# A change to a kernel

A Trainium2 kernel in raw Bass. Each change is traced through the code before it is run; then its result is given, and at the end why.

## The inputs

From the reference program:

~~~python
D_MODEL = 1024
BATCH = 1
SEQ = 256
DEPTH = 2
RMS_EPS = 1e-6
GLA_HEADS = 4
GLA_KEY_DIM = 64
GLA_VALUE_DIM = 128
GLA_GATE_RANK = 16
GLA_GATE_NORMALIZER = 16.0
GLA_CHUNK = 64
LRU_WIDTH = 512
LRU_BLOCKS = 8
LRU_CONV_WIDTH = 4
LRU_C = 8.0
DIL_PATTERNS = ((128, 1), (512, 4), (2048, 16))
N_PATTERNS = 3
DIL_HEADS = 4
DIL_HEAD_DIM = 128
ATTN_BLOCK = 128
ROPE_THETA = 500000.0
ROPE_DIMS = DIL_HEAD_DIM // 4
N_BRANCHES = 3
BRANCH_WIDTH = 512
N_EXPERTS = 16
N_GROUPS = 4
EXPERTS_PER_GROUP = N_EXPERTS // N_GROUPS
TOPK_GROUPS = 1
TOP_K = 2
EXPERT_FF = 512
MOE_BLOCK = 256
IN_SPLITS = (GLA_HEADS * GLA_KEY_DIM, GLA_HEADS * GLA_KEY_DIM, GLA_HEADS * GLA_VALUE_DIM,
             GLA_HEADS * GLA_VALUE_DIM, GLA_GATE_RANK, LRU_WIDTH, LRU_WIDTH,
             3 * N_PATTERNS * DIL_HEADS * DIL_HEAD_DIM, N_BRANCHES * D_MODEL)
IN_COLS = sum(IN_SPLITS)
kernel_name = 'hybrid_gla_rglru_dilated_moe'
~~~

The reference program's inputs, by name, type and shape:

~~~text
x: float32 [1, 256, 1024]
positions: int32 [1, 256]
norm1_gain: float32 [2, 1024]
w_in: float32 [2, 1024, 10256]
gla_gate_up: float32 [2, 16, 256]
gla_gate_bias: float32 [2, 256]
gla_out_gain: float32 [2, 128]
lru_conv_w: float32 [2, 4, 512]
lru_conv_b: float32 [2, 512]
lru_w_a: float32 [2, 8, 64, 64]
lru_b_a: float32 [2, 512]
lru_w_x: float32 [2, 8, 64, 64]
lru_b_x: float32 [2, 512]
lru_lambda: float32 [2, 512]
q_norm_gain: float32 [2, 128]
k_norm_gain: float32 [2, 128]
w_branch: float32 [2, 3, 512, 1024]
w_out: float32 [2, 1024, 1024]
norm2_gain: float32 [2, 1024]
router_w: float32 [1024, 16]
router_b: float32 [16]
w_gate: float32 [2, 16, 1024, 512]
w_up: float32 [2, 16, 1024, 512]
w_down: float32 [2, 16, 512, 1024]
~~~

## The kernel

This version passes the check below. Parts that the changes do not touch are left out, as marked.

~~~python
from contextlib import ExitStack
import numpy as np
import concourse.bass as bass
from concourse import mybir
F32 = mybir.dt.float32
F32R = mybir.dt.float32r
I32 = mybir.dt.int32
ALU = mybir.AluOpType
ACT = mybir.ActivationFunctionType
AX = mybir.AxisListType
P = 128
D = 1024
# ... lines 13 to 20 left out
WC = W // P
# ... lines 22 to 27 left out
NE, NG, FF = 16, 4, 512
FC = FF // P
CAP = 64
PAIRS = NE // 2
NPASS = T // CAP
UNIT = 4096
BLK = 1024
RING = 9
MIX_RING = 3
BASE = 1
C_QK, C_VA, C_OG, C_LOW = 0, 512, 1024, 1536
C_XB = C_LOW + RANK
C_YB = C_XB + W
C_Q = C_YB + W
C_K = C_Q + NPAT * 512
C_V = C_K + NPAT * 512
C_G = C_V + NPAT * 512
TIME_MAJOR = {C_VA} | {a + 512 * p for a in (C_Q, C_K, C_V, C_G, C_G + NPAT * 512) for p in range(NPAT)}
MIXER_UNITS = ([("in", C_VA), ("in", C_QK), ("in", C_XB), ("in", C_YB), ("in", C_OG)]
               + [("in", C_Q + 512 * p) for p in range(NPAT)]
               + [("in", C_K + 512 * p) for p in range(NPAT)]
               + [("in", C_V + 512 * p) for p in range(NPAT)]
               + [("in", C_G), ("branch", 0), ("in", C_G + 512),
                  ("in", C_G + 1024), ("branch", 1), ("in", C_G + 1536),
                  ("in", C_G + 2048), ("in", C_G + 2560), ("branch", 2),
                  ("out", 0), ("out", 1)])
# ... lines 54 to 61 stand in the diff
             ("g", 2, 0), ("g", 2, 1), ("p", 2, 0), ("p", 2, 1))
J_OUT = J_G + len(GATE_JOBS)
J_NORM2 = J_OUT + NT
JOBS = J_NORM2 + NT
STEPS = NH * NT
PIECES = 4
PIECE = UNIT // PIECES
PLAN = [(J_VA + k, k, n) for k in range(J_G - J_VA) for n in range(PIECES)]
for _i, (_kind, _n, _half) in enumerate(GATE_JOBS):
    if _kind == "g":
        _k = MIXER_UNITS.index(("in", C_G + 512 * (2 * _n + _half)))
        PLAN += [(J_G + _i, _k, n) for n in range(PIECES)]
    else:
        _k = MIXER_UNITS.index(("branch", _n))
        PLAN += [(J_G + _i, _k, 2 * _half + n) for n in range(2)]
# ... lines 77 to 81 left out
def pieces_used(i):
    return sum(n != last_piece(PLAN[n][0]) for n in range(min(i + 1, len(PLAN) - PIECES)))
def columns(widths):
    out, at = {}, 0
# ... lines 86 to 90 left out
CONST, NCONST = columns([
    ("ident", P), ("freq", ROPE), ("eps", 1), ("mean", 1), ("ones", P), ("before", P), ("gla_mask", P),
    ("band", NPAT * T), ("iota", T + CAP), ("caps", NPASS), ("key4", NG), ("key16", NE),
# ... lines 94 to 99 left out
def build(nc, x, positions, const, par, gain1, gain2, w_mix, w_gate, w_up, w_down, out):
    with ExitStack() as ctx:
        def sb(name, shape, dt=F32):
            return ctx.enter_context(nc.sbuf_tensor(name, shape, dt))
        class Signal:
            def __init__(self, name, per, base=0):
                self.sem = ctx.enter_context(nc.semaphore(name))
                self.per = per
                self.base = base
            def at(self, l, k):
                return l * self.per + k + self.base
        def sem(name):
            return ctx.enter_context(nc.semaphore(name))
        ring = sb("ring", [P, MIX_RING, UNIT])
# ... lines 114 to 116 left out
        ring_down = sb("ring_down", [P, len(DOWN), UNIT])
        with nc.sbuf_tensor("br_hi", [P, 2, BLK], F32R) as br_hi, nc.sbuf_tensor("br_lo", [P, 2, BLK], F32R) as br_lo:
            pass
        ring_up = sb("ring_up", [P, UNIT])
        with nc.sbuf_tensor("below_sel", [P, 2 * BLK], F32), nc.sbuf_tensor("sel", [P, NT, 4 * CAP], F32R) as sel, \
# ... lines 122 to 130 left out
        with nc.sbuf_tensor("hT_hi", [P, DC, T], F32R) as hT_hi, nc.sbuf_tensor("hT_lo", [P, DC, T], F32R) as hT_lo:
            pass
        ring_odd = sb("ring_odd", [P, UNIT])
# ... lines 134 to 147 left out
        slotp = [ctx.enter_context(nc.psum_tensor(f"slot{i}", [P, 1024], F32)) for i in range(2)]
# ... lines 149 to 163 left out
        def slot_mem(slot):
            if slot in EARLY_ODD[:2]:
                return blk(8 + 4 * EARLY_ODD.index(slot), 4)
            if slot == EARLY_ODD[2]:
                return ring_odd[:, :]
            if slot == UP[1]:
                return ring_up[:, :]
            return ring_down[:, DOWN.index(slot), :] if slot in DOWN else ring[:, slot, :]
# ... lines 172 to 200 left out
        hTs = blk(4, width=FC * P)
        rank2 = blk(5, off=736, width=NE * NT).rearrange("p (e t) -> p e t", e=NE)
        gw2 = blk(5, off=768, width=NE * NT).rearrange("p (e t) -> p e t", e=NE)
        gslot = blk(5, off=800, width=2)
        def rt(i, n=NT * NE):
            return blk(5, off=32 * i, width=n)
        ss, sd, rinv = small[:, 0:2], small[:, 2:4], small[:, 4:6]
        etot = small[:, 6:14]
        asum, arinv = small[:, 14:22], small[:, 30:38]
        grinv = small[:, 85:93]
        asd = (small[:, 22:30], small[:, 76:84])
        amax, anegm, aden, arden = (small[:, 38 + i:39 + i] for i in range(4))
        posf = small[:, 42:44]
        spz, sps, sp2, spp, sp_neg, sp_pos = (small[:, 44 + 4 * i:48 + 4 * i] for i in range(6))
        total_pairs = small[0:1, 68:69]
        npass = small[0:1, 69:70]
# ... lines 217 to 222 stand in the diff
        gain1_in = sem("gain1_in")
        par_in, gain2_in = sem("par_in"), sem("gain2_in")
        setup_step, setup_act, rope_ready = sem("setup_step"), sem("setup_act"), sem("rope_ready")
        pairs_known = sem("pairs_known")
        job_done = Signal("job_done", JOBS)
        hi_ready, lo_ready = Signal("hi_ready", len(PLAN)), Signal("lo_ready", len(PLAN))
        piece_used = Signal("piece_used", pieces_used(len(PLAN) - 1))
        br_hi_ready, br_lo_ready = Signal("br_hi_ready", 3), Signal("br_lo_ready", 3)
        mgT_ps = Signal("mgT_ps", 2)
        mg_hi_ready, mg_lo_ready = Signal("mg_hi_ready", 2), Signal("mg_lo_ready", 2)
        hT_hi_ready = Signal("hT_hi_ready", NT)
        taken = [Signal(f"taken{i}", JOBS // 2, BASE) for i in range(2)]
        dve_step = Signal("dve_step", 85)
        rms_sq, rms_sd = Signal("rms_sq", 2 * NT), Signal("rms_sd", 2 * NT)
        xn_ready, rinv_ready = Signal("xn_ready", NT), Signal("rinv_ready", NT)
        tr_half, hT_half = Signal("tr_half", NT), Signal("hT_half", NT)
        rw_ready, parts_ps, parts_sb = Signal("rw_ready", 1), Signal("parts_ps", NT), Signal("parts_sb", NT)
        zero_one_ready, group_known = sem("zero_one_ready"), Signal("group_known", 1)
        low_ps, low_sb, z_ps = Signal("low_ps", 1), Signal("low_sb", 1), Signal("z_ps", 1)
        z_abs, decay_exp, decay_ln = Signal("z_abs", 1), Signal("decay_exp", 1), Signal("decay_ln", 1)
        cum_ready, exps_ready, gqk_ready = Signal("cum_ready", 1), Signal("exps_ready", 1), Signal("gqk_ready", 1)
        gsc_ps, gsc_sb = Signal("gsc_ps", 1), Signal("gsc_sb", 1)
        kdT_ps, kdT_sb = Signal("kdT_ps", 1), Signal("kdT_sb", 1)
        kv_ps, state_ready = Signal("kv_ps", 1), Signal("state_ready", 1)
        go_ps, go_sq, gmean_ps, grms = Signal("go_ps", 1), Signal("go_sq", 1), Signal("gmean_ps", 1), Signal("grms", 1)
        gdiag_ready, grinv_ps = Signal("gdiag_ready", 1), Signal("grinv_ps", 1)
        brA_ready = Signal("brA_ready", 1)
        lam_abs, lam_exp, lam_ready = Signal("lam_abs", 1), Signal("lam_exp", 1), Signal("lam_ready", 1)
        pad_ready, xc_ready = Signal("pad_ready", 1), Signal("xc_ready", 1)
        lru_ps, lru_sig, lru_at = Signal("lru_ps", 2), Signal("lru_sig", 2), Signal("lru_at", 1)
        lru_m, lru_sqrt, brB_ready = Signal("lru_m", 1), Signal("lru_sqrt", 1), Signal("brB_ready", 1)
        att_sq, att_sd, att_in = Signal("att_sq", 6), Signal("att_sd", 6), Signal("att_in", 6)
        attT_ps, attT_sb = Signal("attT_ps", 6), Signal("attT_sb", 6)
        sc_ps, sc_sb, sc_max, sc_exp, prob_ready = (Signal(n, STEPS) for n in
                                                    ("sc_ps", "sc_sb", "sc_max", "sc_exp", "prob_ready"))
        probT_ps, probT_sb, ao_ps, ao_sb = (Signal(n, STEPS) for n in ("probT_ps", "probT_sb", "ao_ps", "ao_sb"))
        merged_ready = Signal("merged_ready", 4)
        logit_ps, rt_max, rt_exp = Signal("logit_ps", 1), Signal("rt_max", 1), Signal("rt_exp", 1)
        member_ready, rank_ps, count_ps = (Signal(n, 1) for n in ("member_ready", "rank_ps", "count_ps"))
# ... lines 262 to 267 stand in the diff
        x_add = [sem(f"x_add{t}") for t in range(NT)]
        slot_done = (gate_ps, gate_ps, gu_ps, gu_ps, y_ps, y_ps, gate_ps, gate_ps, gu_ps)
        block = ctx.enter_context(nc.Block())
        settled = sem("settled")
# ... lines 272 to 284 stand in the diff
                return flat.rearrange("p (c n) -> p c n", n=512)
            return flat if kind == "out" or at in TIME_MAJOR else flat.rearrange("p (c n) -> p c n", c=DC)
        def source(i):
            _, k, n = PLAN[i]
            if MIXER_UNITS[k][0] == "branch":
                view = ring[:, k % MIX_RING, :].rearrange("p (c n) -> p c n", c=WC)
                half, n = n // 2, n % 2
                return view[:, 2 * n:2 * n + 2, half * 512:(half + 1) * 512]
            view = in_layout(i, ring[:, k % MIX_RING, :])
            if len(view.shape) == 2:
                return view[:, n * PIECE:(n + 1) * PIECE]
            width = view.shape[2] // PIECES
            return view[:, :, n * width:(n + 1) * width]
        def piece_of(parts, i):
            return in_layout(i, parts[:, i % PIECES, :])
        @block.sync
        def _(sp):
# ... lines 302 to 305 left out
            for l in range(DEPTH):
                def unit_used(k):
                    sp.wait_ge(lo_ready.sem, lo_ready.at(l, unit_pieces(k)))
                def first_gain():
                    sp.wait_ge(gu_ps, start + BASE)
                    settle(sp)
                    sp.dma_start(gain_b, gain1[l]).then_inc(gain1_in, 16)
                def mixer_unit(k):
                    slot = k % MIX_RING
                    if k < MIX_RING:
                        sp.wait_ge(slot_done[slot], start + BASE)
                    else:
                        unit_used(k - MIX_RING)
                    settle(sp)
                    dst = ring[:, slot, :]
                    if k == 0:
                        for n in range(PIECES):
                            sp.dma_start(dst[:, n * PIECE:(n + 1) * PIECE], w_mix[l, 0, :, n * PIECE:(n + 1) * PIECE])\
                                .then_inc(quarter[n], 16)
                            if n == 0:
                                first_gain()
                        return
                    sp.dma_start(dst, w_mix[l, k]).then_inc(loaded[slot], 16)
                for k in range(len(MIXER_UNITS)):
                    mixer_unit(k)
                    if k == 0 and l == 0:
                        sp.dma_start(prm[:, :], par[0]).then_inc(par_in, 16)
                    if k == 1 and l == 0:
                        sp.dma_start(cst[:, NFIRST:], const[:, NFIRST:]).then_inc(more_consts_in, 16)
                    if k == MIX_RING - 1:
# ... lines 336 to 346 stand in the diff
                settle(sp)
                expert_weights(EARLY_ODD[0], start + 1)
                for k in units[:1]:
                    unit_used(k)
                    settle(sp)
                    expert_weights(k % MIX_RING, start)
                sp.wait_ge(mg_lo_ready.sem, mg_lo_ready.at(l, 2))
                settle(sp)
                expert_weights(EARLY_ODD[1], start + 1)
                sp.wait_ge(job_done.sem, job_done.at(l, J_OUT))
                settle(sp)
                expert_weights(UP[1], start)
                for k in units[1:]:
                    unit_used(k)
                    settle(sp)
# ... lines 362 to 369 stand in the diff
                        sp.wait_ge(slot_done[slot], it + BASE)
                        settle(sp)
                        expert_weights(slot, it)
                def refill_early(slots, it):
                    for slot in slots:
# ... lines 375 to 392 stand in the diff
                if l + 1 < DEPTH:
                    sp.dma_start(prm[:, :], par[l + 1]).then_inc(par_in, 16)
                settle(sp)
                end = sp.value_load(pairs_end[0:1, 0:1], min_val=0, max_val=DEPTH * NPASS * PAIRS)
                with sp.If(end > start + PAIRS):
# ... lines 398 to 405 stand in the diff
                settle(sp)
                sp.dma_start(out.rearrange("b (t p) d -> p (b t) d", p=P)[:, t, :], xs[:, t, :]).then_inc(x_out, 16)
            sp.wait_ge(x_out, 16 * NT)
            sp.wait_ge(par_in, 16 * DEPTH)
            sp.wait_ge(gain1_in, 16 * DEPTH)
            sp.wait_ge(gain2_in, 16 * DEPTH)
        @block.tensor
        def _(pe):
            mm = nc.tensor.matmul
            for s in (taken[0].sem, taken[1].sem, *x_add, gate_ps, gu_ps, y_ps, mix_ps):
                pe.sem_inc(s, BASE)
            pe.wait_ge(consts_in, 16)
            def keep_busy(n):
                for _ in range(n):
                    mm(M0[:, 768:768 + P], ident, ident, start=True, stop=True)
            start = 0
            for l in range(DEPTH):
# ... lines 423 to 440 left out
                def router_parts(t):
                    for half in range(2):
# ... lines 443 to 446 left out
                        for cc in range(4 * half, 4 * half + 4):
                            g = cc % 4 * LOW
                            last = mm(M0[g:g + LOW, t * 512:t * 512 + P], rwg[:, cc, :], hT[:, cc, t * P:(t + 1) * P],
                                      start=half == 0, stop=half == 1, skip_group_check=True)
                    last.then_inc(parts_ps.sem, 1)
                def stay_busy(n):
                    for _ in range(n):
                        mm(slotp[1][:, 0:P], ident, ident, start=True, stop=True)
# ... lines 455 to 461 left out
                def channel_major(j, h_hi, h_lo, middle=None):
# ... lines 463 to 466 left out
                    for n, i in enumerate(pieces):
                        parts = parts_of(i, h_hi, h_lo)
                        for m in range(tiles):
                            for cc in range(rows):
                                for k, (w, h) in enumerate(parts):
                                    last = mm(o[:, (n * tiles + m) * T:(n * tiles + m + 1) * T],
# ... lines 473 to 477 left out
                def time_major(j, h_hi=hT_hi, h_lo=hT_lo, between=None):
                    pieces = [i for i in range(len(PLAN)) if PLAN[i][0] == j]
                    o = open_slot(j)
                    for n, i in enumerate(pieces):
                        pe.wait_ge(lo_ready.sem, lo_ready.at(l, i + 1))
                        hi, lo = w_hi[:, i % PIECES, :], w_lo[:, i % PIECES, :]
                        for t in range(NT):
                            if j == J_VA and n == 0:
                                taken_wait(J_NORM1 + t)
                            for cc in range(2):
                                for k, (w, h) in enumerate(((hi, h_hi), (hi, h_lo), (lo, h_hi))):
                                    last = mm(o[:, t * 512:(t + 1) * 512], h[:, 2 * n + cc, t * P:(t + 1) * P],
# ... lines 490 to 511 left out
                for cc in range(DC):
                    for k, part in enumerate((hT_hi, hT_lo)):
                        g = cc % 4 * LOW
                        last = mm(M0[g:g + LOW, 512:512 + T], low[:, cc, :], part[:, cc, :].bitcast(F32),
                                  start=cc < 4 and k == 0, stop=cc >= 4 and k == 1, skip_group_check=True)
# ... lines 517 to 520 left out
                for g in range(2):
                    last = mm(M0[:, g * T:(g + 1) * T], prm[:, a + g * P:a + (g + 1) * P],
# ... lines 523 to 527 left out
                def lru_gates(name, dst):
                    wv = q(name).rearrange("p (c n) -> p c n", c=WC)
                    for cc in range(WC):
                        last = mm(dst[:, cc * T:(cc + 1) * T], wv[:, cc, :], xcv[:, cc, :], start=True, stop=True)
# ... lines 532 to 541 left out
                for hh in range(2):
                    for g in range(2):
                        for t in range(NT):
                            cols = slice(g * T + t * P, g * T + (t + 1) * P)
                            last = mm(M1[:, (hh * 4 + g * 2 + t) * P:(hh * 4 + g * 2 + t + 1) * P],
# ... lines 547 to 555 left out
                settle(pe)
                for n in (0, 2, 1):
                    b = (n % 2) * CH
                    for g in range(2):
                        col = (512 if n % 2 == 0 else 0) + (n // 2 * 2 + g) * P
                        for hh in range(2):
                            kd = kdT[b:b + CH, (g * 2 + n // 2) * P + hh * DK:(g * 2 + n // 2) * P + (hh + 1) * DK]
                            vv = va[b:b + CH, (n // 2) * 512 + (2 * g + hh) * DV:(n // 2) * 512 + (2 * g + hh + 1) * DV]
                            last = mm(M0[hh * DK:(hh + 1) * DK, col:col + DV], kd, vv, start=True, stop=True)
                last.then_inc(kv_ps.sem, 1)
                def gla_out(n):
# ... lines 567 to 572 left out
                    for hh, g, t in units[3 * n - 3:3 * n]:
                        o = M1[:, (hh * 4 + g * 2 + t) * P:(hh * 4 + g * 2 + t + 1) * P]
                        hd = 2 * g + hh
                        last = mm(o, va[:, t * 512 + hd * DV:t * 512 + (hd + 1) * DV],
                                  gsc[:, (hh * 4 + g * 2 + t) * P:(hh * 4 + g * 2 + t + 1) * P],
                                  start=True, stop=False, skip_group_check=True)
                        for c2 in range(2 * t, 2 * t + 2):
                            if c2:
                                last = mm(M1[:, (hh * 4 + g * 2) * P + c2 * CH:(hh * 4 + g * 2) * P + (c2 + 1) * CH],
                                          state[hh * DK:(hh + 1) * DK, (g * 3 + c2 - 1) * DV:(g * 3 + c2) * DV],
                                          q_dec[hh * DK:(hh + 1) * DK, g * T + c2 * CH:g * T + (c2 + 1) * CH],
                                          start=False, stop=c2 == 2 * t + 1, skip_group_check=True)
# ... lines 585 to 589 left out
                for b in range(NT * HG):
                    last = mm(M0[:, b:b + 1], gsq[:, b * P:(b + 1) * P], c("mean"), start=True, stop=True)
# ... lines 592 to 606 left out
                for i in range(2):
                    last = mm(M0[:, i * 512:(i + 1) * 512], ones, gsq[:, i * 512:(i + 1) * 512],
# ... lines 609 to 616 left out
                def att_scores(s):
# ... lines 618 to 625 left out
                    for p in range(NPAT):
                        last = mm(M0[:, p * wide:(p + 1) * wide],
# ... lines 628 to 638 left out
                def att_out(s):
# ... lines 640 to 643 left out
                    for i in range(n):
                        p, kt = i // (t + 1), i % (t + 1)
                        last = mm(M0[:, 896:1024], v_att[p][:, kt * 512 + h * P:kt * 512 + (h + 1) * P],
                                  probT[:, i * P:(i + 1) * P], start=i == 0, stop=i == n - 1, skip_group_check=True)
# ... lines 648 to 675 left out
                def out_product(t, cc, parts):
                    for half in range(2):
                        for k, (w, h) in enumerate(parts):
                            last = mm(slotp[t][:, half * 512:(half + 1) * 512], h[:, cc, t * P:(t + 1) * P],
# ... lines 680 to 684 left out
                for cc in range(WC):
                    parts = parts_of(piece0 + cc, hT_hi, hT_lo)
                    for t in range(NT):
                        if cc == 0:
                            open_slot(J_OUT + t)
                        last = out_product(t, cc, parts)
# ... lines 691 to 703 left out
                for t in range(NT):
                    pe.wait_ge(parts_sb.sem, parts_sb.at(l, t + 1))
                    last = mm(M1[:, 512 + t * NE:512 + (t + 1) * NE], lparts[t], c("fold"), start=True, stop=True)
# ... lines 707 to 716 left out
                mm(M1[:, 0:2 * NE], before_r[:, :], member[:, :], start=True, stop=False, skip_group_check=True)
                mm(M1[:, NE:2 * NE], ones_r[:, :], member[:, 0:NE], start=False, stop=True,
                   skip_group_check=True).then_inc(rank_ps.sem, 1)
                mm(M1[:, 512:512 + NE], ones_r[:, :], member[:, 0:NE], start=True, stop=False, skip_group_check=True)
                mm(M1[:, 512:512 + NE], ones_r[:, :], member[:, NE:2 * NE], start=False, stop=True,
                   skip_group_check=True).then_inc(count_ps.sem, 1)
                stay_busy(3)
                G0, G1 = slotp
                def gather(quad, r, first=False):
                    bank = (r + 1) % 2
                    if r >= 2:
                        pe.wait_ge(xg_sb, 4 * quad + (r - 1))
                    for c2 in range(2):
                        cc = 2 * r + c2
                        o = G0[:, bank * 512 + c2 * 256:bank * 512 + (c2 + 1) * 256]
                        for t in range(NT):
                            for k, part in enumerate((hn_hi, hn_lo)):
                                if first and r == c2 == 0 and t == 1:
                                    done = (hn_hi_ready, hn_lo_ready)[k]
                                    pe.wait_ge(done.sem, done.at(l, NT))
# ... lines 737 to 744 stand in the diff
                    pe.wait_ge(x_add[1], n)
                    for t in range(NT):
                        o = (G1, M1)[t]
                        for half in range(2):
                            for k, part in enumerate((ys_hi, ys_lo)):
                                last = mm(o[:, half * 512:(half + 1) * 512], selT[:, odd, t * P:(t + 1) * P],
                                          part[:, half * 512:(half + 1) * 512], start=k == 0, stop=k == 1)
                        last.then_inc(mix_ps, 1)
                pe.wait_ge(hn_lo_ready.sem, hn_lo_ready.at(l, 1))
                pe.wait_ge(sel_hot, start // 2 + 1)
                for r in range(4):
                    gather(start // 2, r, first=True)
                def next_pairs():
                    pe.wait_ge(pairs_known, l + 1)
# ... lines 759 to 777 stand in the diff
                    pe.wait_ge(h_ready, it + 1)
                    for f in range(FC):
                        last = nc.tensor.transpose(G0[:, f * P:(f + 1) * P], hs[:, f * P:(f + 1) * P], ident)
                    last.then_inc(hT_ps, 1)
                    if not odd:
                        pe.wait_ge(sel_ready, it // 2 + 1)
                        for i in range(2):
                            for t in range(NT):
                                last = nc.tensor.transpose(G0[:, 512 + i * T + t * P:512 + i * T + (t + 1) * P],
                                                           selw[:, t, i * P:(i + 1) * P], ident)
                        last.then_inc(selT_ps, 1)
                    elif not final:
                        pe.wait_ge(sel_hot, it // 2 + 2)
                        pe.wait_ge(selT_sb, it // 2 + 1)
                        gather(it // 2 + 1, 0)
                        pe.wait_ge(hT_sb, it + 1)
# ... lines 794 to 816 stand in the diff
                    pair(it + 1, 1)
                pair(last_two, 0)
                pair(last_two + 1, 1, final=True)
                mix(last_two + 2, 1, last_two // 2 + 1)
                start = end
        @block.scalar
        def _(act):
            A = nc.scalar.activation
            act.dma_start(pos_i[:, :], positions.rearrange("b (t p) -> p (b t)", p=P),
                          allow_slow_non_contiguous=True).then_inc(pos_in, 16)
            act.wait_ge(consts_in, 16)
            start = 0
            for l in range(DEPTH):
                high_parts = [0]
                def split_ahead(j, n):
                    for i in range(high_parts[0], min(last_piece(j) + n + 1, len(PLAN))):
                        _, k, _ = PLAN[i]
                        slot = k % MIX_RING
                        if k == 0:
                            act.wait_ge(quarter[i], 16 * (l + 1))
                        elif all(PLAN[b][1] != k for b in range(i)):
                            act.wait_ge(loaded[slot], arrivals(slot, l, start, k // MIX_RING + 1))
# ... lines 839 to 861 left out
                for t in range(NT):
                    if l == 0:
                        act.wait_ge(x_in[t], 16)
                    else:
                        act.wait_ge(x_add[t], start + BASE)
# ... lines 867 to 944 left out
                def qk_stats(u):
# ... lines 946 to 951 left out
                    for g in range(NT * NH):
                        s = slice(g * DH, (g + 1) * DH)
# ... lines 954 to 977 left out
                for u in range(6):
# ... lines 979 to 982 left out
                    elif j < J_G:
# ... lines 984 to 1068 left out
                settle(act)
                end = act.value_load(pairs_end[0:1, 0:1], min_val=0, max_val=DEPTH * NPASS * PAIRS)
                def pair(it, odd):
                    act.wait_ge(gate_ps, it + 1 + BASE)
                    A(silu_g, M0[:, 0:FF], ACT.Silu).then_inc(silu_ready, 1)
                    act.wait_ge(hT_ps, it + 1)
                    A(hTs, slotp[0][:, 0:FC * P], ACT.Copy).then_inc(hT_sb, 1)
                    act.wait_ge(selT_sb, it // 2 + 1)
                    for half in range(2):
                        s = slice(half * 512, (half + 1) * 512)
                        if half:
                            act.wait_ge(y_ps, it + 1 + BASE)
                        else:
                            act.wait_ge(y_half, it + 1)
                        A(ys_hi[:, s], slotp[1][:, s], ACT.Copy, scale=gslot[:, odd:odd + 1])\
                            .then_inc(y_hi_ready, 1)
                for n in range(PAIRS - 2):
                    pair(start + n, n % 2)
                with act.Fori(start + PAIRS - 2, end, 2) as it:
                    pair(it, 0)
                    pair(it + 1, 1)
                start = end
        @block.vector
        def _(dve):
            v = nc.vector
            setup = [0]
            def first(ins):
# ... lines 1096 to 1098 left out
            first(v.memset(total_pairs, 0.0))
            dve.wait_ge(consts_in, 16)
            dve.wait_ge(pos_in, 16)
            first(v.tensor_copy(posf, pos_i[:, :]))
            for t in range(NT):
                first(v.tensor_scalar(sinb[:, t, :], c("freq"), posf[:, t:t + 1], None, ALU.mult))
            turns = turn_f[:, :].rearrange("p (t r) -> p t r", t=NT)
            first(v.tensor_scalar(turns, sinb[:, :, :], float(np.float32(1 / (2 * np.pi))), None, ALU.mult))
            first(v.tensor_scalar(turns, turns, float(1.5 * 2 ** 23), None, ALU.add))
            first(v.tensor_scalar(turns, turns, float(-1.5 * 2 ** 23), None, ALU.add))
            rest = 2 * np.pi
            for bits in (8, 8, 8, 24):
                scale = 2.0 ** (bits - 1 - np.floor(np.log2(abs(rest))))
                part = np.rint(rest * scale) / scale
                rest -= part
                first(v.scalar_tensor_tensor(out=sinb[:, :, :], in0=turns, scalar=float(-part), in1=sinb[:, :, :],
                                             op0=ALU.mult, op1=ALU.add))
            below_pi = float(np.nextafter(np.float32(np.pi), np.float32(0)))
            first(v.tensor_scalar(sinb[:, :, :], sinb[:, :, :], below_pi, -below_pi, ALU.min, ALU.max))
            first(v.scalar_tensor_tensor(out=cosb[:, :, :], in0=sinb[:, :, :], scalar=-1.0, in1=sinb[:, :, :],
# ... lines 1119 to 1121 left out
            for l in range(DEPTH):
# ... lines 1123 to 1156 left out
                for t in range(NT):
                    dve.wait_ge(hT_hi_ready.sem, hT_hi_ready.at(l, t + 1))
                    s = slice(t * P, (t + 1) * P)
# ... lines 1160 to 1173 left out
                for odd in (15, 13, 11, 9, 7, 5, 3):
                    link(v.scalar_tensor_tensor(out=spp, in0=spp, scalar=1.0 / odd, in1=sp2, op0=ALU.add, op1=ALU.mult))
# ... lines 1176 to 1192 left out
                for n in range(NT * T // CH):
                    s = slice(n * CH, (n + 1) * CH)
# ... lines 1195 to 1233 left out
                for cc in range(WC):
                    s = slice(cc * T, (cc + 1) * T)
# ... lines 1236 to 1312 left out
                def merged_low(half):
                    dve.wait_ge(mg_hi_ready.sem, mg_hi_ready.at(l, half + 1))
                    rows = slice(half * WC, (half + 1) * WC)
# ... lines 1316 to 1364 left out
                    v.tensor_copy(before_r[:, :], c("before")).then_inc(zero_one_ready, 1)
# ... lines 1366 to 1433 left out
                ins = v.tensor_tensor(gsel.rearrange("p (t g) -> p t g", t=NT), key, per_tile(red[4], NG), ALU.is_equal)
# ... lines 1435 to 1451 left out
                def select(it, e=None, base=0):
                    if e is None:
                        e = it // 2 % (PAIRS // 2) * 4
                        base = nc.s_assert_within((it - start) // PAIRS * CAP, 0, T,
                                                  skip_runtime_bounds_check_because="npass is at most T / CAP")
                    hot = sel[:, :, :].rearrange("p t (e s) -> p t e s", e=4)
                    v.tensor_tensor(hot, c("iota")[:, bass.ds(base, CAP)].unsqueeze(1).unsqueeze(1)
                                    .broadcast_to((P, NT, 4, CAP)),
                                    rank2[:, bass.ds(e, 4), :].rearrange("p e t -> p t e").unsqueeze(3)
                                    .broadcast_to((P, NT, 4, CAP)), ALU.is_equal).then_inc(sel_hot, 1)
                    dve.wait_ge(sel_hot, it // 2 + 1)
                    v.tensor_tensor(selw.rearrange("p t (e s) -> p t e s", e=4), hot,
                                    gw2[:, bass.ds(e, 4), :].rearrange("p e t -> p t e").unsqueeze(3)
                                    .broadcast_to((P, NT, 4, CAP)), ALU.mult).then_inc(sel_ready, 1)
                def take_gather(quad, r):
                    dve.wait_ge(xg_ps, 4 * quad + r + 1)
                    bank = (r + 1) % 2
                    v.tensor_tensor(xgT[:, 2 * r:2 * r + 2, :],
                                    slotp[0][:, bank * 512:(bank + 1) * 512].rearrange("p (c s) -> p c s", c=2),
                                    g2[:, 2 * r:2 * r + 2].unsqueeze(2).broadcast_to((P, 2, 4 * CAP)), ALU.mult)\
# ... lines 1472 to 1480 left out
                link(v.scalar_tensor_tensor(out=total_pairs, in0=npass, scalar=float(PAIRS), in1=total_pairs,
# ... lines 1482 to 1485 left out
                settle(dve)
                last_two = dve.value_load(pairs_end[0:1, 1:2], min_val=0, max_val=DEPTH * NPASS * PAIRS)
                end = dve.value_load(pairs_end[0:1, 0:1], min_val=0, max_val=DEPTH * NPASS * PAIRS)
# ... lines 1489 to 1495 left out
                def pair(it, odd, first=False, final=False, n=None):
                    dve.wait_ge(silu_ready, it + 1)
                    dve.wait_ge(gu_ps, it + 1 + BASE)
                    v.tensor_tensor(hs, silu_g, M0[:, FF:2 * FF], ALU.mult).then_inc(h_ready, 1)
                    if not first:
                        add_mix(it)
                    if not odd:
                        dve.wait_ge(selT_ps, it // 2 + 1)
                        wT = slotp[0][:, 512:1024].rearrange("p (i t) -> p i t", i=2)
                        v.tensor_scalar(selT[:, :, :], wT, 0.0, None, ALU.is_gt)
                        v.tensor_reduce(gslot, wT, AX.X, ALU.add).then_inc(selT_sb, 1)
                        if not final:
                            select(it + 2, 2 * n + 4) if n is not None else select(it + 2)
                    elif not final:
                        for r in (0, 1):
                            take_gather(it // 2 + 1, r)
                    dve.wait_ge(selT_sb, it // 2 + 1)
                    for half in range(2):
                        s = slice(half * 512, (half + 1) * 512)
                        dve.wait_ge(y_hi_ready, 2 * it + half + 1)
                        v.scalar_tensor_tensor(out=ys_lo[:, s], in0=slotp[1][:, s], scalar=gslot[:, odd:odd + 1],
                                               in1=ys_hi[:, s], op0=ALU.mult, op1=ALU.subtract)\
                            .then_inc(y_lo_ready, 1)
                    if odd and not final:
                        for r in (2, 3):
                            take_gather(it // 2 + 1, r)
                pair(start, 0, first=True, n=0)
                pair(start + 1, 1, n=1)
                pair(start + 2, 0, n=2)
                pair(start + 3, 1, n=3)
                with dve.Fori(start + 4, last_two, 2) as it:
                    pair(it, 0)
                    pair(it + 1, 1)
                pair(last_two, 0, final=True)
                pair(last_two + 1, 1, final=True)
# ... lines 1531 to 1535 left out
def constants(router_w, router_b):
# ... lines 1537 to 1550 left out
    put("iota", 1 + np.arange(T + CAP)[None, :])
    put("caps", (CAP * np.arange(NPASS))[None, :])
# ... lines 1553 to 1596 left out
def mixer_weights(a):
    k = np.zeros((DEPTH, len(MIXER_UNITS), P, UNIT), np.float32)
    for l in range(DEPTH):
        for u, (kind, at) in enumerate(MIXER_UNITS):
            w = {"in": lambda: a["w_in"][l][:, at:at + 512], "branch": lambda: a["w_branch"][l, at],
                 "out": lambda: a["w_out"][l][at * 512:(at + 1) * 512]}[kind]()
            k[l, u] = w.reshape(-1, P, w.shape[1]).transpose(1, 0, 2).reshape(P, UNIT)
    return k
def kernel(**inputs):
    import concourse.bacc as _bacc
    from concourse.bass_utils import run_bass_kernel_spmd as _run
    a = {name: np.ascontiguousarray(v) for name, v in inputs.items()}
# ... lines 1609 to 1615 left out
    for name in ("w_gate", "w_up", "w_down"):
        rows = a[name].shape[2] // P
        arrays[name] = np.ascontiguousarray(a[name].reshape(DEPTH, NE, rows, P, -1).transpose(0, 1, 3, 2, 4))\
            .reshape(DEPTH, NE, P, UNIT)
    nc = _bacc.Bacc("TRN2", target_bir_lowering=False, num_devices=1, dynamic_dma_scratch_size=2048)
    args = [nc.dram_tensor(f"in_{n}", v.shape, mybir.dt.from_np(v.dtype), kind="ExternalInput").ap()
            for n, v in arrays.items()]
    out = nc.dram_tensor("out_x", a["x"].shape, F32, kind="ExternalOutput").ap()
    build(nc, *args, out)
    r = _run(nc, [{f"in_{n}": v for n, v in arrays.items()}], core_ids=[0])
    return r.results[0]["out_x"]
~~~

## The check

Each version is built for the chip and then run in the instruction-level simulator with its race detector on. The run must end, and the outputs must be finite and agree with the reference within bounds. A version can fail by a data race, a semaphore race, a deadlock, NaN or inf, wrong values, a read of memory that it has not written, or a refusal by the build. The simulator fills memory that was never written with NaN and refuses most reads of bytes that still belong to an earlier tile. The race detector takes semaphore waits and drains, with what follows from them, as order. Queue order serves between TensorE's matmuls and transposes, except in the row-tile case below; on another engine it does not order a compute instruction's write after an earlier compute instruction's read, whatever the distance. It also counts as data races, when nothing orders them, two engines on one PSUM bank and 32-partition quadrant, reads included; two matmuls from different row tiles of one tiling mode into one bank and quadrant; and two Pool instructions in which different Q7 cores both read or both write the same 16 partitions, the cores being counted from each operand's start partition. A wait on an engine's compute instruction covers its earlier compute instructions. Most reads of SBUF or PSUM bytes last written under another tensor's name are refused, padding included.

## Change 1, to the kernel above

~~~diff
--- before.py
+++ after.py
@@ -54,8 +54,12 @@
 MIX_USES = [len(MIXER_UNITS[s::MIX_RING]) if s < MIX_RING else 0 for s in range(RING)]
 MIX_USES[0] -= 1
 GATE, UP, DOWN = (0, 1), (2, 3), (4, 5)
-EARLY, EARLY_ODD, LATE = (0, 1, 2), (6, 7, 8), (3, 4, 5)
+EARLY, EARLY_ODD, LATE = (0, 1, 2), (6, 7, 8), (3,)
 EXPERT_SLOTS = ((GATE, UP), ((6, 7), (8, 3)))
+FILL_PARTS = {0: {2: 4}, 1: {2: 4}, 2: {2: 2}, 3: {1: 2, 2: 2}, 6: {3: 2}, 7: {3: 2}, 8: {3: 2}}
+def more_parts(slot, layers, k=PAIRS):
+    fills = FILL_PARTS.get(slot, {})
+    return 16 * (layers * sum(n - 1 for n in fills.values()) + sum(n - 1 for pair, n in fills.items() if pair <= k))
 J_NORM1, J_VA, J_QK, J_XB, J_YB, J_OG, J_Q, J_K, J_V, J_G = 0, 2, 3, 4, 5, 6, 7, 10, 13, 16
 GATE_JOBS = (("g", 0, 0), ("p", 0, 0), ("g", 0, 1), ("p", 0, 1),
              ("g", 1, 0), ("p", 1, 0), ("g", 1, 1), ("p", 1, 1),
@@ -217,6 +221,7 @@
         cmp4 = small[0:1, 70:74]
         mxc = small[0:1, 74:75]
         loaded = [sem(f"loaded{s}") for s in range(RING)]
+        tail_loaded = [sem(f"tail_loaded{i}") for i in range(len(DOWN))]
         consts_in, more_consts_in, pos_in, x_out = sem("consts_in"), sem("more_consts_in"), sem("pos_in"), sem("x_out")
         x_in = [sem(f"x_in{t}") for t in range(NT)]
         quarter = [sem(f"quarter{n}") for n in range(PIECES)]
@@ -262,6 +267,7 @@
         hn_hi_ready, hn_lo_ready = Signal("hn_hi_ready", NT), Signal("hn_lo_ready", NT)
         sel_ready, sel_hot, xg_ps, xg_sb = sem("sel_ready"), sem("sel_hot"), sem("xg_ps"), sem("xg_sb")
         gate_ps, gu_ps, silu_ready, h_ready = sem("gate_ps"), sem("gu_ps"), sem("silu_ready"), sem("h_ready")
+        gate_part, up_part, y_part = Signal("gate_part", 4), Signal("up_part", 2), Signal("y_part", 2)
         hT_ps, hT_sb, selT_ps, selT_sb = sem("hT_ps"), sem("hT_sb"), sem("selT_ps"), sem("selT_sb")
         y_half, y_ps, y_hi_ready, y_lo_ready = sem("y_half"), sem("y_ps"), sem("y_hi_ready"), sem("y_lo_ready")
         mix_ps = sem("mix_ps")
@@ -272,13 +278,14 @@
         def settle(eng):
             eng.sem_inc(settled, 1)
         def arrivals(slot, l, start, k):
-            return 16 * (l * MIX_USES[slot] + k - (slot == 0)) + start * (8 if slot in EARLY else 16)
-        def expert_arrivals(slot, l, it):
+            return 16 * (l * MIX_USES[slot] + k - (slot == 0)) + start * 8 + more_parts(slot, l, 0)
+        def expert_arrivals(slot, l, it, k):
+            more = more_parts(slot, l, k)
             if slot in EARLY:
-                return 16 * (l + 1) * MIX_USES[slot] + 8 * it + 16
+                return 16 * (l + 1) * MIX_USES[slot] + 8 * it + 16 + more
             if slot in EARLY_ODD:
-                return 8 * it + 8
-            return 16 * (l + 1) * MIX_USES[slot] + 16 * (it + 1)
+                return 8 * it + 8 + more
+            return 16 * (it + 1) + more
         def in_layout(i, flat):
             kind, at = MIXER_UNITS[PLAN[i][1]]
             if kind == "branch":
@@ -336,11 +343,15 @@
                         sp.wait_ge(x_add[NT - 1], start + BASE)
                         settle(sp)
                         sp.dma_start(g2[:, :], gain2[l]).then_inc(gain2_in, 16)
-                def expert_weights(slot, it):
+                def expert_weights(slot, it, n=0, parts=1):
                     w = (w_gate, w_up, w_down, w_gate, w_up)[slot // 2]
                     e = 2 * (it % PAIRS) + slot % 2
                     src = w[l:l + 1, bass.ds(e, 1)].rearrange("o e p n -> p (o e n)")
-                    sp.dma_start(slot_mem(slot), src).then_inc(loaded[slot], 16)
+                    s = slice(n * UNIT // parts, (n + 1) * UNIT // parts)
+                    sp.dma_start(slot_mem(slot)[:, s], src[:, s])                        .then_inc(tail_loaded[slot - DOWN[0]] if slot in DOWN and n else loaded[slot], 16)
+                def down_weights(it, n):
+                    for slot in DOWN:
+                        expert_weights(slot, it, n, 2)
                 units = range(len(MIXER_UNITS) - MIX_RING, len(MIXER_UNITS))
                 sp.wait_ge(br_lo_ready.sem, br_lo_ready.at(l, 3))
                 sp.wait_ge(ao_sb.sem, ao_sb.at(l, STEPS))
@@ -362,8 +373,8 @@
                     expert_weights(k % MIX_RING, start)
                 sp.wait_ge(job_done.sem, job_done.at(l, J_OUT + NT))
                 settle(sp)
-                for slot in DOWN:
-                    expert_weights(slot, start)
+                down_weights(start, 0)
+                down_weights(start, 1)
                 expert_weights(EARLY_ODD[2], start + 1)
                 def refill(slots, it):
                     for slot in slots:
@@ -375,18 +386,54 @@
                         sp.wait_ge(slot_done[slot], it - 1 + BASE)
                         settle(sp)
                         expert_weights(slot, it)
+                def refill_down(it):
+                    sp.wait_ge(y_ps, it + BASE)
+                    settle(sp)
+                    down_weights(it, 0)
+                    down_weights(it, 1)
                 def pair(it, early_next):
-                    refill(LATE[:1], it)
+                    refill(LATE, it)
                     refill_early(early_next[:1], it + 1)
-                    refill(LATE[1:], it)
+                    refill_down(it)
                     refill_early(early_next[1:], it + 1)
-                refill_early(EARLY, start + 2)
-                refill(LATE, start + 1)
-                for n in range(2, PAIRS - 2, 2):
-                    pair(start + n, EARLY_ODD)
-                    pair(start + n + 1, EARLY)
-                pair(start + PAIRS - 2, EARLY_ODD)
+                for n in range(3):
+                    sp.wait_ge(gate_part.sem, gate_part.at(l, n + 1))
+                    settle(sp)
+                    for slot in EARLY[:2]:
+                        expert_weights(slot, start + 2, n, 4)
+                sp.wait_ge(gate_ps, start + 1 + BASE)
+                settle(sp)
+                for slot in EARLY[:2]:
+                    expert_weights(slot, start + 2, 3, 4)
+                def after_up(k, early):
+                    sp.wait_ge(up_part.sem, up_part.at(l, k + 1))
+                    settle(sp)
+                    expert_weights(UP[1], start + k + 1, 0, 2)
+                    expert_weights(early, start + k + 2, 0, 2)
+                    sp.wait_ge(gu_ps, start + k + 1 + BASE)
+                    settle(sp)
+                    expert_weights(UP[1], start + k + 1, 1, 2)
+                    expert_weights(early, start + k + 2, 1, 2)
+                    sp.wait_ge(y_part.sem, y_part.at(l, k + 1))
+                    settle(sp)
+                    down_weights(start + k + 1, 0)
+                    sp.wait_ge(y_ps, start + k + 1 + BASE)
+                    settle(sp)
+                    down_weights(start + k + 1, 1)
+                after_up(0, EARLY[2])
+                sp.wait_ge(gate_part.sem, gate_part.at(l, 4))
+                settle(sp)
+                for slot in EARLY_ODD[:2]:
+                    expert_weights(slot, start + 3, 0, 2)
+                sp.wait_ge(gate_ps, start + 2 + BASE)
+                settle(sp)
+                for slot in EARLY_ODD[:2]:
+                    expert_weights(slot, start + 3, 1, 2)
+                after_up(1, EARLY_ODD[2])
+                for n in range(3, PAIRS - 1):
+                    pair(start + n, (EARLY_ODD, EARLY)[n % 2])
                 refill(LATE, start + PAIRS - 1)
+                refill_down(start + PAIRS - 1)
                 sp.wait_ge(job_done.sem, job_done.at(l, JOBS))
                 settle(sp)
                 sp.wait_ge(pairs_known, l + 1)
@@ -398,8 +445,10 @@
                     with sp.Fori(start + PAIRS, end, 2) as it:
                         refill_early(EARLY, it)
                         refill(LATE, it)
+                        refill_down(it)
                         refill_early(EARLY_ODD, it + 1)
                         refill(LATE, it + 1)
+                        refill_down(it + 1)
                 start = end
             for t in range(NT):
                 sp.wait_ge(x_add[t], start + BASE)
@@ -737,8 +786,10 @@
                                 last = mm(o, part[:, t, cc * P:(cc + 1) * P], sel[:, t, :],
                                           start=t == k == 0, stop=t == NT - 1 and k == 1)
                     last.then_inc(xg_ps, 1)
-                def expert_loaded(slot, it):
-                    pe.wait_ge(loaded[slot], expert_arrivals(slot, l, it))
+                def expert_loaded(slot, it, k):
+                    pe.wait_ge(loaded[slot], expert_arrivals(slot, l, it, k))
+                def down_loaded(slot, it, n):
+                    pe.wait_ge(tail_loaded[slot - DOWN[0]] if n else loaded[slot], 16 * (it + 1))
                 def mix(n, odd, quads):
                     pe.wait_ge(y_lo_ready, 2 * n)
                     pe.wait_ge(selT_sb, quads)
@@ -759,19 +810,23 @@
                     settle(pe)
                     last_two = pe.value_load(pairs_end[0:1, 1:2], min_val=0, max_val=DEPTH * NPASS * PAIRS)
                     return last_two, pe.value_load(pairs_end[0:1, 0:1], min_val=0, max_val=DEPTH * NPASS * PAIRS)
-                def pair(it, odd, first=False, final=False):
+                def pair(it, odd, k=PAIRS, first=False, final=False):
                     for stage, slots in enumerate(EXPERT_SLOTS[odd]):
                         for cc in range(DC):
                             if stage == 0 and cc % 4 == 0:
                                 pe.wait_ge(xg_sb, it // 2 * 4 + cc // 2 + 2)
                             for i in range(2):
                                 if cc == 0:
-                                    expert_loaded(slots[i], it)
+                                    expert_loaded(slots[i], it, k)
                                 wv = slot_mem(slots[i]).rearrange("p (c n) -> p c n", c=DC)
                                 at = (2 * odd + i) * CAP
                                 last = mm(M0[i * CAP:(i + 1) * CAP, stage * FF:(stage + 1) * FF],
                                           xgT[:, cc, at:at + CAP], wv[:, cc, :],
                                           start=cc == 0, stop=cc == DC - 1)
+                            if stage == 0 and cc in ((1, 3, 5) if k == 0 else (3,) if k == 1 else ()):
+                                last.then_inc(gate_part.sem, 1)
+                            if stage == 1 and cc == 3 and k < 2:
+                                last.then_inc(up_part.sem, 1)
                         last.then_inc((gate_ps, gu_ps)[stage], 1)
                     if not first:
                         mix(it, 1 - odd, it // 2 + odd)
@@ -794,23 +849,28 @@
                         gather(it // 2 + 1, 1)
                     pe.wait_ge(hT_sb, it + 1)
                     pe.wait_ge(x_add[0], it + BASE)
-                    for half in range(2):
-                        for f in range(FC):
-                            for i in range(2):
-                                if half == 0 and f == 0:
-                                    expert_loaded(DOWN[i], it)
-                                wv = slot_mem(DOWN[i]).rearrange("p (c n) -> p c n", c=FC)
-                                last = mm(G1[i * CAP:(i + 1) * CAP, half * 512:(half + 1) * 512],
-                                          hTs[:, f * P + i * CAP:f * P + (i + 1) * CAP],
-                                          wv[:, f, half * 512:(half + 1) * 512], start=f == 0, stop=f == FC - 1)
-                        last.then_inc((y_half, y_ps)[half], 1)
+                    for part in range(2):
+                        for half in range(2):
+                            for f in range(2 * part, 2 * part + 2):
+                                for i in range(2):
+                                    if half == 0 and f == 2 * part:
+                                        down_loaded(DOWN[i], it, part)
+                                    wv = slot_mem(DOWN[i]).rearrange("p (c n) -> p c n", c=FC)
+                                    last = mm(G1[i * CAP:(i + 1) * CAP, half * 512:(half + 1) * 512],
+                                              hTs[:, f * P + i * CAP:f * P + (i + 1) * CAP],
+                                              wv[:, f, half * 512:(half + 1) * 512], start=f == 0, stop=f == FC - 1,
+                                              skip_group_check=True)
+                            if part == 1:
+                                last.then_inc((y_half, y_ps)[half], 1)
+                            elif half == 1 and k < 2:
+                                last.then_inc(y_part.sem, 1)
                     if odd and not final:
                         gather(it // 2 + 1, 2)
                         gather(it // 2 + 1, 3)
-                pair(start, 0, first=True)
-                pair(start + 1, 1)
-                pair(start + 2, 0)
-                pair(start + 3, 1)
+                pair(start, 0, 0, first=True)
+                pair(start + 1, 1, 1)
+                pair(start + 2, 0, 2)
+                pair(start + 3, 1, 3)
                 last_two, end = next_pairs()
                 with pe.Fori(start + 4, last_two, 2) as it:
                     pair(it, 0)
~~~

### Trace

1. The hunks in order.
- Constants: `LATE` becomes `(3,)`. `FILL_PARTS` and `more_parts` appear.
- Semaphores: two `tail_loaded`, plus `gate_part` (4 per layer), `up_part` (2) and `y_part` (2).
- `arrivals` and `expert_arrivals` are rewritten with the extra part counts.
- `expert_weights` takes `n, parts`, slices both sides and chooses the semaphore. `down_weights` is new.
- SP: the first DOWN fill goes in two parts. `refill_down` and `after_up` are new, and the schedule for pairs 1 to 3 changes.
- SP dynamic loop: `refill_down` is added after each `refill(LATE, ...)`.
- PE: new waits with `k`, new increments inside the gate and up stages, and the down product reordered as part, half, f over both banks of `slotp[1]`.

2. Slices against readers. Gate and up views are `"p (c n)"` with c=8, n=512, UNIT 4096. Four parts are 1024 columns each, so part n holds cc 2n and 2n+1. Two parts are 2048 columns, cc 0-3 and 4-7. The down view has c=4, n=1024, so part 0 is f 0,1 and part 1 is f 2,3, with all 1024 columns of each. `for f in range(2 * part, 2 * part + 2)` reads just those. Source and destination share `s`. The partition dimension stays 128 and each row is one contiguous run.

3. Can a part be overwritten while still read? Gates of pair start: `cc in (1, 3, 5)` at k=0 increments `gate_part`. SP waits 4l+1, 4l+2, 4l+3 and writes parts 0, 1, 2 of slots 0 and 1. Part 3 waits `gate_ps` ≥ start+2, and with BASE 1 that is pair start's own increment. The increment sits on the i=1 matmul, and the Trainium skill's TensorE page says matmuls complete in program order, so i=0 is covered.

4. Gates of pair start+1, slots 6 and 7: cc==3 at k=1 is the fourth count, 4l+4, which frees cc 0-3. `gate_ps` ≥ start+3 frees the rest. Per-layer counts are 3+1=4, matching `Signal("gate_part", 4)`.

5. Up weights: `after_up(0, 2)` waits `up_part` 2l+1, from pair start's stage 1 at cc 3, which reads slots 2 and 3. It writes half 0 of slot 3 for start+1 and of slot 2 for start+2. The second halves wait `gu_ps` ≥ start+2. `after_up(1, 8)` does this for slots 3 and 8 after pair start+1, whose stage 1 uses `(8, 3)`. Expert parity is `slot % 2`: 2 and 8 are even, 3 is odd, as the readers expect.

6. Down weights: `y_part` is incremented at part 0, half 1, k<2, after both halves have read f 0,1. Then SP writes part 0 of slots 4 and 5. Part 1 waits `y_ps` ≥ start+k+2, pair start+k's own increment. From pair 3 on, `refill_down(it)` waits `y_ps` ≥ it+1, the count of pair it-1. No hole.

7. Do the counts match the increments? With l=0, start=0:
- Slot 0 at k=2: one extra fill after the first gives 8·2+16=32, plus 3·16, so 80 past the mixer. Real: 16 for pair 0 plus 4·16 is 80.
- Slot 2 at k=2: 32+16=48; real 16+32.
- Slot 3 at k=1: 32+16=48; real 16+32. At k=2: 48+32=80; real 80. At k=3: 64+32=96; real 96.
- Slot 6 at k=3: 8·3+8+16=48; real 16+32. At k=5 with default PAIRS: 48+16=64; real 64.
- Slots 4 and 5: `16 * (it + 1)` on `loaded` and on `tail_loaded`; every fill, dynamic passes included, posts 16 on each.

8. Layer 1 with start=8: slot 0 for mixer units gives 8·8=64 plus `more_parts(0, 1, 0)`=48. Real: 4 fills, one in 4 parts, is 7·16=112, equal. Slot 3 at pair 8, k=0: 16·9+32=176; real 8 fills plus 2 extra parts is 160, plus 16 for the new one, 176. Extra passes add single fills in `Fori`, which the `start` term counts.

9. Can a later DMA fill an earlier count? The skill's DMA page warns that two DMAs in flight on one semaphore mix their increments. Slot 0's four parts share `loaded[0]`, but the only wait after them asks for the full sum, so none may be missing. The preceding wait of pair start stands before the matmuls that raise `gate_part`, hence before any new part is issued. Slots 2, 3, 6, 7, 8 behave alike. For DOWN the two parts would conflict, since part 0 is waited alone; `tail_loaded[slot - DOWN[0]] if slot in DOWN and n else loaded[slot]` separates them. The next part 0 is issued after `y_part` or `y_ps`, both past the wait on `loaded[4]`. No early match.

10. Does the reordered down product keep its sums? Half 0 is bank 0 and half 1 bank 1 of `slotp[1]`; i=0 covers partitions 0-63 and i=1 64-127, different quadrants. `start=f == 0` clears each bank-quadrant set once, in part 0. Part 1 runs with start false onto set bits. The PSUM page's danger, a second open group clearing the first's bits in the same bank and quadrant, does not occur. Nothing writes G1 in between; the gathers write G0.

11. Bank collision with readers? Bank 1 is now first written earlier than before, after `pe.wait_ge(x_add[0], it + BASE)`, a wait that stood before both halves, and after `mix` waited `y_lo_ready` ≥ 2n for the previous pair's readers of both halves. `mix` writes both halves of G1 and its adder raises `x_add[0]`; `add_mix` is left out. After `y_half` ScalarE and VectorE read bank 0 while TensorE writes only bank 1 (part 1, half 1). VectorE's bank 1 read waits `y_hi_ready` 2it+2, which follows `y_ps`. Closed for printed lines.

12. Deadlock? Pair start needs slots 0-3 and both DOWN parts, all issued before the first `gate_part` wait. Pair start+1 needs 6, 7, 8 (issued early) and 3, 4, 5 from `after_up(0)`. Pair start+2 needs 0 and 1 (four parts), 2 and 3, then DOWN from `after_up(1)`. Pair start+3 needs 6, 7, 8 (issued) and slot 3 and DOWN from `pair(start + 3, EARLY)`, which also fills 0 for start+4 on `gate_ps` of pair start+2. The loop n=3..6 gives early fills for 4, 5, 6, 7; the last `refill` and `refill_down` serve start+7. Each SP wait in this schedule of the pairs names a PE event whose weights were issued earlier.

13. Build concerns. No matmul takes two increments: 1, 3, 5 and up cc 3 are never cc 7, and `y_part` is on part 0 only. `PAIRS` is defined before `more_parts`. Calls `pair(start, 0, 0, first=True)` fit the signature; the loop and final pairs take k=PAIRS, so post no part signals. Five more semaphores: the printed declarations come to roughly 125 to 130, below the 256 on the core, of which some are reserved. SBUF does not grow. More register-valued SP addresses appear in layer 1, of the same expression as before.

14. Weighing: no fault was followed to a failure. The riskiest new access is the half-slot DMA into weights of a pair still multiplying, above all DOWN part 0 before the down product ends. `elif half == 1 and k < 2` closes it, since that increment follows the last read of f 0,1, and the separate `tail_loaded` keeps the counts distinct. Forecast: the version should pass; the remaining doubt lies in left-out lines and register use on SP.

Verdict before the run: it passes the check (chance of passing: 90 in 100).

### Result

The version passed the check. It also gave the right result on a Trainium2 chip.

## Why change 1 passed

A near version failed with a semaphore race:

~~~text
SemaphoreRace: PE (I-3086) waits for semaphore $104 loaded4 >= 16, which can be met by SP (I-162) (incremented it to 16) and also by SP (I-164) (incremented it to 32): on hardware the wait may pass after either.
~~~

From that version to this one:

~~~diff
--- before.py
+++ after.py
@@ -222,4 +222,5 @@
         mxc = small[0:1, 74:75]
         loaded = [sem(f"loaded{s}") for s in range(RING)]
+        tail_loaded = [sem(f"tail_loaded{i}") for i in range(len(DOWN))]
         consts_in, more_consts_in, pos_in, x_out = sem("consts_in"), sem("more_consts_in"), sem("pos_in"), sem("x_out")
         x_in = [sem(f"x_in{t}") for t in range(NT)]
@@ -280,6 +281,4 @@
             return 16 * (l * MIX_USES[slot] + k - (slot == 0)) + start * 8 + more_parts(slot, l, 0)
         def expert_arrivals(slot, l, it, k):
-            if slot in DOWN:
-                return 32 * (it + 1)
             more = more_parts(slot, l, k)
             if slot in EARLY:
@@ -350,5 +349,5 @@
                     src = w[l:l + 1, bass.ds(e, 1)].rearrange("o e p n -> p (o e n)")
                     s = slice(n * UNIT // parts, (n + 1) * UNIT // parts)
-                    sp.dma_start(slot_mem(slot)[:, s], src[:, s]).then_inc(loaded[slot], 16)
+                    sp.dma_start(slot_mem(slot)[:, s], src[:, s])                        .then_inc(tail_loaded[slot - DOWN[0]] if slot in DOWN and n else loaded[slot], 16)
                 def down_weights(it, n):
                     for slot in DOWN:
@@ -791,5 +790,5 @@
                     pe.wait_ge(loaded[slot], expert_arrivals(slot, l, it, k))
                 def down_loaded(slot, it, n):
-                    pe.wait_ge(loaded[slot], 32 * it + 16 * (n + 1))
+                    pe.wait_ge(tail_loaded[slot - DOWN[0]] if n else loaded[slot], 16 * (it + 1))
                 def mix(n, odd, quads):
                     pe.wait_ge(y_lo_ready, 2 * n)
~~~

The easiest break is the first DOWN fill. SP issues `down_weights(start, 0)` and `down_weights(start, 1)` with no wait between them, while PE waits for part 0 alone before reading f 0 and 1.

In the near version both halves of slot 4 incremented `loaded[slot]`, and PE waited for `32 * it + 16 * (n + 1)`, which is 16 at it=0, n=0. The message names that wait, `loaded4 >= 16`, and two SP increments, I-162 to 16 and I-164 to 32. They are likely part 0 and part 1 of slot 4.

The deciding rule is in the message and in the Trainium skill's DMA page. A DMA's 16 counts come from engines that finish independently, so two DMAs in flight on one semaphore can together fill a count before the first has landed.

Here `tail_loaded[slot - DOWN[0]] if slot in DOWN and n else loaded[slot]` gives part 1 its own semaphore, and `down_loaded` waits for `16 * (it + 1)` on each. Within a layer, the next part 0 waits for `y_part` or `y_ps`, both past PE's wait for the current part 0. Within a layer, the next part 1 waits for `y_ps`, past the tail wait.

The gate and up parts may share a semaphore, because their readers wait once for the full sum: slot 0 expects 16·8+80 at pair 2 and gets 16·8+16+64.

The trace in hindsight. The forecast was right. Step 9 decided it: it saw that the DOWN parts "would conflict, since part 0 is waited alone", and named the `tail_loaded` line. The near run confirms this. Steps 7 and 8 recount correctly.

One count is off. Step 13 says the printed declarations "come to roughly 125 to 130" semaphores, but they come to 131 with the five new ones. That is still below the 256 on the core, of which some are reserved.

Step 11 rested partly on `add_mix`, whose body is left out. The pass with the race detector on settles that order, the reordered accumulation in `slotp[1]`, and SP's register use at build. The separate chip run gave the right result.

To carry over. When one DMA fill is split into parts and the consumer waits for the first part alone, check that no later part in flight increments the same semaphore. Parts may share one if each increment that a wait does not count is ordered after that wait or after the increments it counts, as when the reader waits for their full sum and the next fill is issued after that wait.
